# A change to a kernel

A Trainium2 kernel in raw Bass. Each change is traced through the code before it is run; then its result is given, and at the end why.

## The inputs

From the reference program:

~~~python
D_MODEL = 1024
BATCH = 1
SEQ = 256
DEPTH = 1
ATT_Q_HEADS = 8
ATT_KV_HEADS = 2
ATT_HEAD_DIM = 64
WINDOW = 128
ATT_BLOCK = 128
GLA_HEADS = 4
GLA_DK = 64
GLA_DV = 128
GLA_GATE_RANK = 16
GLA_GATE_NORMALIZER = 16.0
GLA_CHUNK = 64
N_EXPERTS = 32
TOP_K = 4
D_EXPERT = 1024
SWIGLU_LIMIT = 7.0
SWIGLU_ALPHA = 1.702
MOE_BLOCK = 128
NORM_EPS = 1e-6
ATT_WIDTH = ATT_Q_HEADS * ATT_HEAD_DIM
ATT_KV_WIDTH = ATT_KV_HEADS * ATT_HEAD_DIM
GLA_K_WIDTH = GLA_HEADS * GLA_DK
GLA_V_WIDTH = GLA_HEADS * GLA_DV
MIX_WIDTH = ATT_WIDTH + GLA_V_WIDTH
IN_SPLITS = (ATT_WIDTH, ATT_KV_WIDTH, ATT_KV_WIDTH, GLA_K_WIDTH, GLA_K_WIDTH, GLA_V_WIDTH, GLA_V_WIDTH, GLA_GATE_RANK)
IN_WIDTH = 2 * ATT_WIDTH + 2 * ATT_KV_WIDTH + 2 * GLA_K_WIDTH + 2 * GLA_V_WIDTH + GLA_GATE_RANK - ATT_WIDTH
HEAD_DIM = 64
NSA_HEADS = 4
NSA_W = NSA_HEADS * HEAD_DIM
NSA_CMP_LEN = 32
NSA_CMP_STRIDE = 16
NSA_CMP_HIDDEN = 256
NSA_SEL_BLOCK = 64
NSA_TOPN = 16
NSA_WINDOW = 512
MOBA_HEADS = 4
BIG = 1e9
def setup_inputs(seed=0):
    out = dict(first_inputs(seed))
    for name, value in second_inputs(seed + 1).items():
        if name != "x":
            out[name + "_2"] = value
    for name, value in third_inputs(seed + 2).items():
        if name != "x":
            out[name + "_3"] = value
    return out
def setup_inputs(seed=0):
    import zlib
    import numpy as np
    out = dict(_drawn_inputs(seed))
    spreads = {}
    factors = {'g_post_mix': 2.821,
     'g_post_ffn': 5.619,
     'sinks': 3.042,
     'b_mlp1': 4.62,
     'b_mlp2': 5.574,
     'c_3': 8.0,
     'w_ada_3': 8.0,
     'b_ada_3': 8.0,
     'norm1_3': 8.0,
     'norm2_3': 8.0,
     'w_in_3': 8.0,
     'w_ret_o_3': 8.0,
     'q_norm_3': 8.0,
     'kv_norm_3': 8.0,
     'w_uq_3': 8.0,
     'w_ukv_3': 8.0,
     'w_mla_o_3': 8.0,
     'w_out_3': 8.0,
     'w_grp_3': 8.0,
     'b_grp_3': 64.0,
     'w_exp_3': 8.0,
     'b_exp_3': 64.0,
     'w1_3': 8.0,
     'w3_3': 8.0,
     'w2_3': 8.0,
     'final_norm_3': 7.933}
    for name, (base, spread) in spreads.items():
        noise = np.random.default_rng([zlib.crc32(name.encode()), seed]).standard_normal(out[name].shape)
        drawn = base * np.exp(spread * noise) if base else spread * noise
        out[name] = __import__('jax').numpy.asarray(drawn.astype(out[name].dtype))
    for name, factor in factors.items():
        out[name] = (out[name] * factor).astype(out[name].dtype)
    return out
~~~

## The kernel

This version passes the check below. Parts that the changes do not touch are left out, as marked.

~~~python
from contextlib import ExitStack
import numpy as np
import concourse.bass as bass
from concourse import mybir
F32 = mybir.dt.float32
ALU = mybir.AluOpType
ACT = mybir.ActivationFunctionType
AX = mybir.AxisListType
P = 128
S = 256
NT = S // P
D = 1024
KT = D // P
# ... lines 14 to 18 left out
CONVW = 31
FF2 = 4096
SLOTS = 3
SLAB = 4096
BANK = 512
# ... lines 24 to 27 left out
PASSES = E1 + TOP1 * S // C1
# ... lines 29 to 38 left out
BLK, PART = 16, 4
NBLK, NPART = S // BLK, BLK // PART
# ... lines 41 to 52 left out
    first, end, first_slab, release, product, slab = {}, {}, {}, [], 0, 0
# ... lines 54 to 60 left out
        end[name] = product
# ... lines 62 to 82 left out
    before = np.broadcast_to((e[None, :] < e[:, None]).reshape(1, -1), (P, 1024))
# ... lines 84 to 110 left out
def build(nc, I, out, rel_scratch, dbg=None):
    first, end, first_slab, release = product_plan()
    landed = landed_plan()
    with ExitStack() as ctx:
        def sb(name, shape):
            return ctx.enter_context(nc.sbuf_tensor(name, shape, F32))
        def sem(name):
            return ctx.enter_context(nc.semaphore(name))
# ... lines 119 to 121 left out
        HTY = sb("HTY", [P, SLAB])
        HT = HTY[:, 0:KT * S].rearrange("p (k s) -> p k s", k=KT)
        Y = HTY[:, KT * S:].rearrange("p (a d) -> p a d", a=NT)
# ... lines 125 to 133 left out
        ident = sb("ident", [P, P])
# ... lines 135 to 147 left out
        scr = sb("scr", [P, 13312])
        ps = ctx.enter_context(nc.psum_tensor("ps", [P, 8, BANK], F32))
        def shaped(v, shape):
            names = "abcd"[:len(shape)]
            if len(shape) == 1:
                return v
            return v.rearrange(f"p ({' '.join(names)}) -> p {' '.join(names)}",
                               **{k: s for k, s in zip(names, shape)})
        def carve(base, *shape):
            n = int(np.prod(shape))
            assert base + n <= 13312, (base, shape)
            return shaped(scr[:, base:base + n], shape)
# ... lines 160 to 175 left out
        relv = Y[0:8, 1, 0:BANK]
        onehot = Y[0:33, 1, BANK:2 * BANK]
        slab_landed = [sem(f"slab_landed{i}") for i in range(SLOTS)]
        product_ready, product_free = sem("product_ready"), sem("product_free")
        consts_landed, first_landed = sem("consts_landed"), sem("first_landed")
        vec_landed = [sem(f"vec_landed{i}") for i in range(GVSLOTS)]
        vec_used = sem("vec_used")
        zeros_ready = sem("zeros_ready")
        rel_stored, rel_landed = sem("rel_stored"), sem("rel_landed")
        moe1_params_landed = sem("moe1_params_landed")
        block2_params_landed, tables_landed, before_landed = sem("block2_params"), sem("tables"), sem("before_landed")
        x_landed, stored = sem("x_landed"), sem("stored")
        dve_step, act_step = sem("dve_step"), sem("act_step")
        var_ready, std_ready = sem("var_ready"), sem("std_ready")
        cond_ready, h1_ready, abs_ready, glog_ready, loglog_ready = (sem(n) for n in (
            "cond_ready", "h1_ready", "abs_ready", "glog_ready", "loglog_ready"))
        mix_ready, h2_ready, route_shift, route_exp, gates_ready = (sem(n) for n in (
            "mix_ready", "h2_ready", "route_shift", "route_exp", "gates_ready"))
        m1 = {n: sem("m1_" + n) for n in (
# ... lines 195 to 197 left out
        m1_up = [sem(f"m1_up{b}") for b in range(2)]
        m1_landed = [sem(f"m1_landed{i}") for i in range(6)]
        m3 = {n: sem("m3_" + n) for n in (
# ... lines 201 to 208 stand in the diff
            "ret_scores", "ret_decayed", "ret_out", "ret_copied", "ret_ready", "mlarope_ready"))
        ret_gated, merge_ready, u2_ready, final_ready, mla_ready, convsilu_ready = (sem(n) for n in (
            "ret_gated", "merge_ready", "u2_ready", "final_ready", "mla_ready", "convsilu_ready"))
        att = {n: sem("att_" + n) for n in (
            "scores", "scores_read", "shift", "probs", "turned", "turned_copied", "out", "out_read", "sink")}
        lin = {n: sem("lin_" + n) for n in (
            "cum", "qdiff", "qexp", "queries", "kexp", "keys", "keys_used", "ddiff", "dexp", "sub", "diag", "diag_used", "tiles",
# ... lines 216 to 222 stand in the diff
        GA, GZ, GL, CUM = carve(4352, S), carve(4608, 2, S), carve(5120, 2, S), carve(5632, 2, S)
        b1row = scr[:, 0:BANK]
        b2row = scr[0:E1, 2560:3584]
# ... lines 226 to 233 left out
        gatesT = scr[0:E1, 3776:4032]
# ... lines 235 to 239 left out
        cmp1, cmp2, before = carve(9664, 32, 32), carve(10688, 32, 32), carve(11776, 32, 32)
        SEL, PROD = carve(512, PASSES, E1), shaped(MOD[:, 0, 0:PASSES // 2 * E1], (PASSES // 2, E1))
        m1_slabs = [shaped(ring[:, j, :], (KT, BANK)) for j in range(3)] + [
            MOD[:, 1:5, :].rearrange("p m (h n) -> p (m h) n", h=2), shaped(HTY[:, :], (KT, BANK)), carve(9216, KT, BANK)]
# ... lines 244 to 250 stand in the diff
        KS = shaped(HTY[:, 0:1536], (3, 2, S))
        Q2, QM = carve(0, 2, S), carve(512, 2, S)
# ... lines 253 to 257 left out
        cmp_b1 = [scr[32 * (kv + 1):32 * (kv + 1) + 1, 13056:13312] for kv in range(2)]
        cw2, pww = carve(12288, 2, 2, 64), carve(12544, 2, S)
# ... lines 260 to 266 stand in the diff
        HG_KD, LQ2 = carve(0, 2, 2, S), carve(1024, 2, NBLK, BLK)
        HG_AT = carve(1824, 4, S), carve(3520, 4, P)
        FFT = carve(0, 32, S)
        RQ, RK = carve(0, 8, S), carve(2048, 8, S)
        RV, RG = carve(4096, NT, D), carve(6144, NT, D)
# ... lines 272 to 275 left out
        MG1, MG2 = carve(0, NT, D), MOD[:, 0:2, :]
        QNT, QPE, KNT, VV = carve(0, 8, S), carve(2048, 2, 4, S), carve(4096, 8, S), carve(9472, NT, D)
        YM = carve(0, NT, D)
# ... lines 279 to 283 left out
        PT3, GSUB, GJOB = scr[0:C, 1280:1536], carve(1536, SUBS, PG3), carve(1560, TURNS)
        GE3 = carve(1600, NT, (ROUNDS * G3 + 1) * PG3)
        zero_row = scr[0:1, 1824:2336]
        XG3, hT3 = carve(5120, KT, C), carve(5888, 2, 4 * C)
        sil3, aS3 = carve(6656, 2, F3), carve(7168, 2, F3)
        YS3, PICK3 = scr[0:C, 7680:8704], carve(8704, NT, 2 * C)
        m3_slabs = [shaped(v.rearrange("p k n -> p (k n)"), (2, KT, F3)) for v in m1_slabs[0:4]] + [
            shaped(v.rearrange("p k n -> p (k n)"), (4, D)) for v in m1_slabs[4:]]
# ... lines 292 to 304 left out
        n_window, n_nsa = 4, 8
        def bias_of(u, pair):
# ... lines 307 to 314 left out
            return m[:, k0:S].unsqueeze(1).to_broadcast([P, 2, nk])
# ... lines 316 to 331 left out
        lin_diag = ps[:, 7, S:S + 8 * PART].rearrange("p (t h i) -> p t h i", t=NT, h=4)
# ... lines 333 to 339 left out
        def _(sp):
# ... lines 341 to 347 left out
            def load(s, dst, src):
                sp.dma_start(dst, src).then_inc(slab_landed[s % SLOTS], 16)
            def column_slabs(w, bounds, view=kpn):
                for lo, hi in zip(bounds, bounds[1:]):
                    s = slab()
                    load(s, slot(s, KT, hi - lo), view(w[:, lo:hi]))
# ... lines 354 to 360 stand in the diff
                return ap.rearrange("(p k) n -> p k n", k=KT)
            wide = list(range(0, 6 * D + 1, BANK))
# ... lines 363 to 403 left out
            for grp in range(2):
# ... lines 405 to 407 left out
                for half in range(2):
                    dst = shaped(ring[:, s % SLOTS, 2304:3072], (3, 4, 64))[:, :, :, 32 * half:32 * half + 32]
                    c = P + 32 * (1 - half)
                    for k in range(3):
                        load(s, dst[:, k], pe_cols[:, k, 4 * grp:4 * grp + 4, c:c + 32])
# ... lines 413 to 448 left out
        def _(pool):
            n = [0]
            def const(dst, src):
                n[0] += 1
                pool.dma_start(dst, src).then_inc(consts_landed, 16)
# ... lines 454 to 523 left out
            pool.wait_ge(m1["sum"], 1)
            pool.dma_start(cw2, I["nsa_cmp_w2_2"][0].rearrange("a (c p) n -> p a c n", p=P)).then_inc(block2_params_landed, 16)
            pool.dma_start(pww, kpn(I["conv_pw_w_2"][0])).then_inc(block2_params_landed, 16)
# ... lines 527 to 533 stand in the diff
            pool.dma_start(decay, I["c_decay"].rearrange("p (h s) -> p h s", h=4)).then_inc(tables_landed, 16)
            pool.dma_start(ropes, I["c_ropes"].rearrange("p (h s) -> p h s", h=4)).then_inc(tables_landed, 16)
# ... lines 536 to 540 left out
        def _(pe):
# ... lines 542 to 556 left out
            def turn(src, ready=None):
                for a in range(NT):
                    if ready is not None:
                        pe.wait_ge(ready, a + 1)
                    for half in range(2):
                        b = bank()
                        for k in range(4):
                            mm = pe.transpose(b[:, P * k:P * (k + 1)], src[:, a, P * (4 * half + k):P * (4 * half + k + 1)],
                                              ident[:, :])
# ... lines 566 to 585 left out
            def col(w, c, n=P):
                return lambda k: w[:, k, c:c + n]
            def twice(w, c):
                return col(w, c, 64), col(w, c, 64)
# ... lines 590 to 596 left out
            def modulation(name, j, i):
                at = i - (4 if name == "ada1b" else 0)
                s = first_slab[name] + at
                weights(s)
                w = slot(s, KT, BANK)
                b = bank()
                for k in range(KT):
# ... lines 604 to 618 stand in the diff
                kind, t, grp, _, _ = units[u]
                q = {"window": Q1[:, 2 * grp + pair, :] if kind == "window" else None, "cmp": Q2[:, pair, :],
# ... lines 621 to 642 left out
            def attend(u):
# ... lines 644 to 647 left out
                for kt in range(-(-nk // P)):
                    n = min(P, nk - P * kt)
                    for h in range(4):
                        mm = pe.transpose(ps[0:n, 6 + kt, P * h:P * (h + 1)], sP[:, h, P * kt:P * kt + n], ident[:, :])
# ... lines 652 to 662 left out
            def attention(u0, u1, between=lambda i: None):
                scores(u0)
                for u in range(u0, u1):
                    if u + 1 < u1:
                        scores(u + 1)
                    between(u - u0)
                    attend(u)
            def linear_attention(n, KDb, LDb, AT, v, dv):
                pe.wait_ge(att["out_read"], n_window + n_nsa * n)
                pe.wait_ge(lin["sub"], n + 1)
                for b in range(1, NPART):
                    for tile in range(NT):
                        for pair in range(2):
                            o = lin_off(b, tile)[:, 64 * pair:64 * (pair + 1)].rearrange("p (h t) -> p h t", h=2)
                            pe.matmul(o, KS[:, b - 1, pair, P * tile:P * (tile + 1)], QS[:, pair, b - 1, :, 32 * tile:32 * (tile + 1)],
                                      start=True, stop=True)
                pe.wait_ge(lin["diag"], n + 1)
                for tile in range(NT):
                    for pair in range(2):
                        for i in range(PART):
                            mm = pe.matmul(lin_diag[:, tile, 2 * pair:2 * pair + 2, i], LDb[:, pair, i, P * tile:P * (tile + 1)],
                                           heads2[:, :], start=True, stop=True)
                mm.then_inc(lin["diag_used"], 1)
                pe.wait_ge(lin["queries"], n + 1)
                for i in range(NBLK):
                    pe.wait_ge(lin["keys"], NBLK * n + i + 1)
                    for tile in range(1 if i < P // BLK else 2):
                        for pair in range(2):
                            if tile == 0:
                                o = ps[:, 4 + pair, :].rearrange("p (h t) -> p h t", h=2)[:, :, BLK * i:BLK * (i + 1)]
                            else:
                                o = ps[:, 6, :].rearrange("p (h t) -> p h t", h=4)[
                                    :, 2 * pair:2 * pair + 2, BLK * i - P:BLK * (i + 1) - P]
                            mm = pe.matmul(o, KDb[:, i % 2, pair, P * tile:P * (tile + 1)], QD[:, pair, i, :, :],
                                           start=True, stop=True)
                    mm.then_inc(lin["keys_used"], 1)
                pe.wait_ge(lin["merged"], n + 1)
                for a in range(NT):
                    for h in range(4):
                        for kt in range(a + 1):
                            w = AT[0][:, h, P * a:P * (a + 1)] if kt == 0 else AT[1][:, h, :]
                            mm = pe.matmul(ps[:, 4 + a, h * dv:(h + 1) * dv], w, v[:, kt, h * dv:(h + 1) * dv],
                                           start=kt == 0, stop=kt == a)
                mm.then_inc(lin["out"], 1)
# ... lines 707 to 868 left out
            pe.wait_ge(x1_ready, 1)
            pe.wait_ge(block2_params_landed, 96)
# ... lines 871 to 899 left out
            pe.wait_ge(blocks_ready, 1)
# ... lines 901 to 929 left out
            pe.wait_ge(conv_ready, 1)
# ... lines 931 to 1158 left out
        def _(act):
# ... lines 1160 to 1162 left out
            def step(ins):
                ins.then_inc(act_step, 1)
                steps[0] += 1
                act.wait_ge(act_step, steps[0])
            def product():
                g = done[0]
                act.wait_ge(product_ready, g + 1)
                done[0] += 1
                return ps[:, g % PBANKS, :]
            def read(dst, src, func=ACT.Copy, **kw):
                act.activation(dst, src, func, **kw).then_inc(product_free, 1)
# ... lines 1174 to 1184 left out
            def wide(dst, func=ACT.Copy):
                for i in range(2):
                    for a in range(NT):
                        b = product()
                        read(dst[:, a, BANK * i:BANK * (i + 1)], b, func)
            def diagonal(b, first_slot, n):
# ... lines 1191 to 1198 stand in the diff
                    kind, t, grp, nk, _ = units[u]
                    st = att_stat[u % 2]
                    act.wait_ge(att["shift"], u + 1)
                    if u >= 1:
                        act.wait_ge(att["turned"], u)
                    if kind == "window":
                        act.activation(st["sink"], st["sink"], ACT.Exp)
                    for h in range(4):
                        ins = act.activation(sP[:, h, 0:nk], sS[:, h, 0:nk], ACT.Exp, bias=st["shift"][:, h:h + 1],
                                             accum_out=st["sum"][:, h:h + 1])
                    ins.then_inc(att["probs"], 1)
                    between(u - u0)
                    act.wait_ge(att["turned"], u + 1)
                    if u >= 1:
                        act.wait_ge(att["out"], u)
                    kts = -(-nk // P)
                    n = min(nk, P)
                    act.activation(sPT[0:n, 0:kts, :, :].rearrange("p k h q -> p k (h q)"), ps[0:n, 6:6 + kts, :], ACT.Copy)\
                        .then_inc(att["turned_copied"], 1)
            def within_blocks(n, LDb):
                act.wait_ge(lin["ddiff"], n + 1)
                act.activation(LQS, LQS, ACT.Exp)
                for b in range(1, NPART):
# ... lines 1222 to 1232 stand in the diff
                        act.wait_ge(lin["keys_used"], NBLK * n + i - 1)
                    for pair in range(2):
                        ins = act.activation(KDb[:, i % 2, pair, 0:BLK * i], cum[:, pair, 0:BLK * i], ACT.Exp,
                                             bias=cum[:, pair, BLK * i - 1:BLK * i], scale=-1.0)
                    ins.then_inc(lin["kexp"], 1)
                act.wait_ge(lin["out"], n + 1)
                for a in range(NT):
                    act.activation(dst[:, a, :], ps[:, 4 + a, 0:4 * dv], ACT.Copy).then_inc(lin["read"], 1)
            def log_sigmoid_part(dst, src):
                step(act.activation(dst, src, ACT.Abs))
                step(act.activation(dst, dst, ACT.Exp, scale=-1.0))
                act.activation(dst, dst, ACT.Ln, bias=1.0).then_inc(loglog_ready, 1)
            act.wait_ge(first_landed, 16 * n_first)
# ... lines 1246 to 1252 stand in the diff
            act.wait_ge(product_free, end["rel"])
            act.dma_start(rel_scratch, relv).then_inc(rel_stored, 16)
# ... lines 1255 to 1260 left out
            read(GQ[:, :, :], two(product()), scale=0.125)
# ... lines 1262 to 1271 left out
            log_sigmoid_part(GL[:, :, :], GZ[:, :, :])
            for i in range(4):
# ... lines 1274 to 1285 stand in the diff
            root(2)
            root(2)
# ... lines 1288 to 1305 left out
            def gate(n, b):
                act.wait_ge(m1["glu"], 2 * n + b + 1)
                act.activation(sig[:, b, :], glu[:, b, :], ACT.Sigmoid, scale=1.702).then_inc(m1["sig"], 1)
# ... lines 1309 to 1336 left out
            for a in range(NT):
                act.activation(Y[:, a, :].rearrange("p (c n) -> p c n", c=2), ps[:, 4 + 2 * a:6 + 2 * a, :], ACT.Copy)\
# ... lines 1339 to 1341 left out
            read(convw[:, :, 0:CONVW], two(product(), 32)[:, :, 0:CONVW])
# ... lines 1343 to 1348 left out
            act.activation(GN[:, :, :], b[:, :, 64:76], ACT.Sigmoid)
# ... lines 1350 to 1353 left out
            read(CA[:, :, CONVW - 1:], two(product()))
            read(CG[:, :, :], two(product()), ACT.Sigmoid)
            read(QH[:, :, :], two(product()))
# ... lines 1357 to 1362 stand in the diff
                read(CMID[64:64 + NCMP, kv, :], b[64:64 + NCMP, 0:P], ACT.Gelu_apprx_tanh)
            read(CHID[:, :, :, :], product()[:, 0:2 * P].rearrange("p (a c n) -> p a c n", a=2, c=2)[:, :, :, 0:NCMP])
            b = product()
# ... lines 1366 to 1385 stand in the diff
            root(2)
            turned()
# ... lines 1388 to 1405 left out
            for h in range(4):
                act.wait_ge(ret_out, h + 1)
                act.activation(Y[:, :, S * h:S * (h + 1)], two(ps[:, 6 + h % 2, :]), ACT.Copy).then_inc(ret_copied, 1)
            root(8)
            wide(MG1, ACT.Sigmoid)
            wide(MG2, ACT.Sigmoid)
# ... lines 1412 to 1425 left out
            attention(n_window + n_nsa, len(units))
# ... lines 1427 to 1481 left out
        def _(dve):
# ... lines 1483 to 1485 left out
            def step(ins):
                ins.then_inc(dve_step, 1)
                steps[0] += 1
                dve.wait_ge(dve_step, steps[0])
            def tell(ins, signal, value):
                ins.then_inc(signal, 1)
                dve.wait_ge(signal, value)
# ... lines 1493 to 1577 left out
            def finish(u):
# ... lines 1579 to 1592 left out
                dst = Y[:, t, at:at + 4 * width].rearrange("p (h d) -> p h d", h=4)
                add = kind in ("sel", "win")
                tell(dve.tensor_tensor(ONSA if add else dst, o, st["inv"].unsqueeze(2).to_broadcast([P, 4, width]), ALU.mult),
                     att["out_read"], u + 1)
                if add:
                    step(dve.tensor_tensor(dst, dst, ONSA, ALU.add))
            def attention(u0, u1, between=lambda i: None):
                shift(u0)
                for u in range(u0, u1):
                    if u + 1 < u1:
                        shift(u + 1)
                    between(u - u0)
                    finish(u)
            def within_blocks(n, q, k, cum, LDb):
                c5 = cum.rearrange("p c (b t j) -> p c b t j", t=NPART, j=PART)
                q4, k4 = (x.rearrange("p c (b i) -> p c b i", i=BLK) for x in (q, k))
                before_part = [KS[:, b - 1].rearrange("p c (b i) -> p c b i", i=BLK)[:, :, :, 0:PART * b] for b in range(1, NPART)]
                c4 = cum.rearrange("p c (b i) -> p c b i", i=BLK)
                shape = [P, PART, S // PART, PART]
                def later(x, pair):
                    return x[:, pair, :].rearrange("p (g i) -> p i g", i=PART).unsqueeze(3).to_broadcast(shape)
                def earlier(x, pair):
                    return x[:, pair, :].unsqueeze(1).to_broadcast([P, PART, S])
                ld4 = [LDb[:, pair].rearrange("p i (g s) -> p i g s", s=PART) for pair in range(2)]
                def parts_before():
                    for pair in range(2):
                        v = c5[:, pair].rearrange("p b t j -> p t b j")
                        step(dve.tensor_tensor(LQS[:, pair], v[:, 1:], v[:, 0:NPART - 1, :, PART - 1:].to_broadcast([P, 3, NBLK, PART]),
                                               ALU.subtract))
                    step(dve.memset(KS, 0.0))
                    for b in range(1, NPART):
                        step(dve.tensor_tensor(before_part[b - 1], c4[:, :, :, PART * b - 1:PART * b].to_broadcast([P, 2, NBLK, PART * b]),
                                               c4[:, :, :, 0:PART * b], ALU.subtract))
                def within_part():
                    for pair in range(2):
                        step(dve.tensor_tensor(ld4[pair], later(cum, pair), earlier(cum, pair).rearrange("p i (g s) -> p i g s", s=PART),
                                               ALU.subtract))
                    tell(dve.tensor_scalar(LDb, LDb, 0.0, None, ALU.min), lin["ddiff"], n + 1)
                def weigh_parts_before():
                    step(dve.memset(QS, 0.0))
                    dve.wait_ge(lin["dexp"], n + 1)
                    for h in range(2):
                        for pair in range(2):
                            rows_ = slice(64 * h, 64 * h + 64)
                            qs = QS[rows_, pair, :, h, :].rearrange("p t (b j) -> p t b j", j=PART)
                            qb = q4[rows_, pair].rearrange("p b (t j) -> p t b j", j=PART)[:, 1:]
                            step(dve.tensor_tensor(qs, qb, LQS[rows_, pair], ALU.mult))
                    for b in range(1, NPART):
                        ins = dve.tensor_tensor(before_part[b - 1], before_part[b - 1], k4[:, :, :, 0:PART * b], ALU.mult)
                        step(ins) if b < NPART - 1 else tell(ins, lin["sub"], n + 1)
                def weigh_within_part():
                    for pair in range(2):
                        step(dve.tensor_tensor(ld4[pair], ld4[pair], later(q, pair), ALU.mult))
# ... lines 1646 to 1652 stand in the diff
                    ins = dve.tensor_tensor(LQb[:, pair, 1:, :], c4[:, pair, 1:, :],
                                            c4[:, pair, 0:NBLK - 1, BLK - 1:BLK].to_broadcast([P, NBLK - 1, BLK]), ALU.subtract)
                    if pair == 0:
# ... lines 1656 to 1664 stand in the diff
                dve.wait_ge(lin["qexp"], n + 1)
                for h in range(2):
                    for pair in range(2):
                        rows_ = slice(64 * h, 64 * h + 64)
                        ins = dve.tensor_tensor(QD[rows_, pair, :, h, :], q4[rows_, pair, :, :], LQb[rows_, pair, :, :], ALU.mult)
# ... lines 1670 to 1673 left out
                for i in range(1, NBLK):
                    dve.wait_ge(lin["kexp"], (NBLK - 1) * n + i)
                    kd = KDb[:, i % 2, :, 0:BLK * i]
# ... lines 1677 to 1679 left out
                for tile in range(NT):
                    a = AT[tile][:, :, 0:P]
                    shape = [P, 4, P // PART, PART]
                    step(dve.tensor_tensor(a.rearrange("p h (g j) -> p h g j", j=PART), lin_diag[:, tile].unsqueeze(2).to_broadcast(shape),
                                           diag.rearrange("p (g j) -> p g j", j=PART).unsqueeze(1).to_broadcast(shape), ALU.mult))
                    a5 = a.rearrange("p h (b t j) -> p t h b j", t=NPART, j=PART)
                    for b in range(1, NPART):
                        step(dve.tensor_tensor(OFFS, lin_off(b, tile).rearrange("p (h b j) -> p h b j", h=4, j=PART),
                                               same[:, :].unsqueeze(1).unsqueeze(3).to_broadcast([P, 4, P // BLK, PART]), ALU.mult))
                        step(dve.tensor_tensor(a5[:, b], a5[:, b], OFFS, ALU.add))
                for pair in range(2):
                    o = ps[:, 4 + pair, :].rearrange("p (h t) -> p h t", h=2)
                    a = AT[0][:, 2 * pair:2 * pair + 2, :]
                    step(dve.tensor_tensor(a[:, :, 0:P], a[:, :, 0:P], o[:, :, 0:P], ALU.add))
                    step(dve.tensor_copy(a[:, :, P:S], o[:, :, P:S]))
                tell(dve.tensor_tensor(AT[1], AT[1], ps[:, 6, :].rearrange("p (h t) -> p h t", h=4), ALU.add),
                     lin["merged"], n + 1)
            def log_sigmoid_sums(n, z, part, cum, factor):
                dve.wait_ge(loglog_ready, n)
                for c in range(2):
                    ins = dve.scalar_tensor_tensor(part[:, c, :], z[:, c, :], 0.0, part[:, c, :], ALU.min, ALU.subtract)
                    if c == 0:
                        step(ins)
                tell(ins, log_ready, 1) if n == 2 else step(ins)
                if factor != 1.0:
                    step(dve.tensor_scalar(part, part, factor, None, ALU.mult))
                for c in range(2):
                    step(dve.tensor_tensor_scan(cum[:, c, :], ones[:, :], part[:, c, :], 0.0, ALU.mult, ALU.add))
# ... lines 1708 to 1712 left out
            def ranks(dst, v, groups, n, c1, c2, order):
                shape = [P, groups, n, n] if groups > 1 else [P, n, n]
                ax = 2 if groups > 1 else 1
                other, own = v.unsqueeze(ax).to_broadcast(shape), v.unsqueeze(ax + 1).to_broadcast(shape)
                o = order[:, 0:n, 0:n]
                if groups > 1:
                    o = o.unsqueeze(1).to_broadcast(shape)
# ... lines 1720 to 1723 left out
                step(dve.tensor_reduce(dst, c1, AX.X, ALU.add))
# ... lines 1725 to 1732 left out
            pieces = within_blocks(0, GQ[:, :, :], GK[:, :, :], CUM[:, :, :], GLA_LD)
# ... lines 1734 to 1794 left out
            shape = [P, PASSES // 2, E1]
            halves = [slice(0, PASSES // 2), slice(PASSES // 2, PASSES)]
            for half in halves:
                number = iota[:, half].unsqueeze(2).to_broadcast(shape)
                step(dve.tensor_tensor(SEL[:, half], number, ESTART.unsqueeze(1).to_broadcast(shape), ALU.is_ge))
                step(dve.tensor_tensor(PROD, number, through.unsqueeze(1).to_broadcast(shape), ALU.is_lt))
                step(dve.tensor_tensor(SEL[:, half], SEL[:, half], PROD, ALU.mult))
            def selected(dst, v):
                for half in halves:
                    step(dve.tensor_tensor(PROD, SEL[:, half], v.unsqueeze(1).to_broadcast(shape), ALU.mult))
                    step(dve.tensor_reduce(dst[:, half], PROD, AX.X, ALU.add))
# ... lines 1806 to 1840 left out
            add_gated_norm(Y, 5, m1["sum_read"], NT)
            dve.sem_inc(x1_ready, 1)
# ... lines 1843 to 1845 left out
            for kv in range(2):
                for r in range(2):
                    for jh in range(2):
                        hs = slice(64 * r, 64 * r + 64)
                        ins = dve.tensor_tensor(
                            BLOCKS[hs, kv, 8 * jh:8 * jh + 8, :], kct[hs, kv, :, jh:jh + NCMP, r],
                            cmp_pe[hs, kv, 8 * jh:8 * jh + 8].unsqueeze(2).to_broadcast([64, 8, NCMP]), ALU.add)
                        if kv + r + jh < 3:
# ... lines 1854 to 1862 stand in the diff
                    for c in range(2):
                        ins = dve.scalar_tensor_tensor(CACC[:, c, :], CA[:, c, k:k + S], convw[:, c, k:k + 1], CACC[:, c, :],
                                                       ALU.mult, ALU.add)
                        if k + c < CONVW:
                            step(ins)
# ... lines 1868 to 1873 stand in the diff
            inverse_roots(NT, 1e-5)
            for a in range(NT):
# ... lines 1876 to 1886 stand in the diff
            for a in range(NT):
                oa = o[:, a, :].rearrange("p (h d) -> p h d", h=4)
                step(dve.tensor_tensor(oa, oa, rstd[:, 4 * a:4 * a + 4].unsqueeze(2).to_broadcast([P, 4, 64]), ALU.mult))
# ... lines 1890 to 1902 left out
            for i, r in enumerate((RQ, RK)):
                dve.wait_ge(product_free, end["u1T"] + 4 * (i + 1))
                x1, x2 = r[:, 0:8:2, :], r[:, 1:8:2, :]
                cos, sin = (ropes[:, i, :].unsqueeze(1).to_broadcast([P, 4, S]) for i in range(2))
# ... lines 1907 to 1912 left out
                step(ins) if r is RQ else tell(ins, rope_ready, 1)
# ... lines 1914 to 1935 left out
            for a in range(NT):
                for h in range(4):
                    moments(Y[:, a, S * h:S * (h + 1)], 4 * a + h)
            inverse_roots(8, 1e-6)
            for a in range(NT):
                for h in range(4):
                    yh = Y[:, a, S * h:S * (h + 1)]
                    center_scale(yh, yh, 4 * a + h)
            tell(dve.tensor_tensor(Y[:, :, :], Y[:, :, :], RG[:, :, :], ALU.mult), ret_ready, 1)
# ... lines 1945 to 1947 left out
            for j in range(2):
                step(dve.tensor_tensor(QPE[:, j, :, :], QPE[:, j, :, :],
                                       ropes[:, 2 + j, :].unsqueeze(1).to_broadcast([P, 4, S]), ALU.mult))
            tell(dve.tensor_tensor(QPE[:, 0, :, :], QPE[:, 0, :, :], QPE[:, 1, :, :], ALU.add), mlarope_ready, 1)
            attention(n_window + n_nsa, len(units))
# ... lines 1953 to 2073 left out
~~~

## The check

Each version is built for the chip and then run in the instruction-level simulator with its race detector on. The run must end, and the outputs must be finite and agree with the reference within bounds. A version can fail by a data race, a semaphore race, a deadlock, NaN or inf, wrong values, a read of memory that it has not written, or a refusal by the build. The simulator fills memory that was never written with NaN and refuses most reads of bytes that still belong to an earlier tile. The race detector takes semaphore waits and drains, with what follows from them, as order. Queue order serves between TensorE's matmuls and transposes, except in the row-tile case below; on another engine it does not order a compute instruction's write after an earlier compute instruction's read, whatever the distance. It also counts as data races, when nothing orders them, two engines on one PSUM bank and 32-partition quadrant, reads included; two matmuls from different row tiles of one tiling mode into one bank and quadrant; and two Pool instructions in which different Q7 cores both read or both write the same 16 partitions, the cores being counted from each operand's start partition. A wait on an engine's compute instruction covers its earlier compute instructions. Most reads of SBUF or PSUM bytes last written under another tensor's name are refused, padding included.

## Change 1, to the kernel above

~~~diff
--- before.py
+++ after.py
@@ -201,8 +201,8 @@
             "rounds", "pick", "pick_back", "gather", "gather_read", "gates", "up", "sil", "hidden", "turn", "turn_read",
             "used", "down_read", "back", "back_read", "scatter", "sum", "sum_read", "zero", "step")}
         m3_landed = [sem(f"m3_landed{i}") for i in range(6)]
-        x1_ready, blocks_ready, conv_ready, convln_ready, keep_ready, log_ready = (sem(n) for n in (
-            "x1_ready", "blocks_ready", "conv_ready", "convln_ready", "keep_ready", "log_ready"))
+        x1_ready, blocks_ready, conv_gated, conv_ready, convln_ready, keep_ready, log_ready = (sem(n) for n in (
+            "x1_ready", "blocks_ready", "conv_gated", "conv_ready", "convln_ready", "keep_ready", "log_ready"))
         y2_ready, relu_ready, x2_ready, u1_ready, cq_ready, rope_ready = (sem(n) for n in (
             "y2_ready", "relu_ready", "x2_ready", "u1_ready", "cq_ready", "rope_ready"))
         ret_scores, ret_decayed, ret_out, ret_copied, ret_ready, mlarope_ready = (sem(n) for n in (
@@ -216,7 +216,8 @@
             "merged", "out", "read")}
         sS, sP, sPT = carve(6400, 4, S), carve(7424, 4, S), carve(8448, 2, 4, P)
         BIASR, BIASCR, flip = carve(6400, 8, S), carve(8448, NT, 4, NCMP), carve(8704, P)
-        ada_bias, ada_quarters = scr[0:6 * D // P, 6144:6144 + P], carve(6272, P)
+        ada_bias = [scr[0:6 * D // P, col:col + P] for col in (6144, 5120)]
+        ada_quarters = carve(6272, P), carve(5248, P)
         Q1, AV = carve(0, 4, S), carve(1024, NT, P)
         GQ, GK = carve(1280, 2, S), carve(1792, 2, S)
         GVV, GG = carve(2304, NT, BANK), carve(3328, NT, BANK)
@@ -244,7 +245,7 @@
         GLA_KD = carve(10496, 2, 2, S)
         LQ = carve(6400, 2, NBLK, BLK)
         GLA_AT = carve(12032, 4, S), carve(4608, 4, P)
-        GLA_LD, HG_LD = carve(10496, 2, PART, S), carve(5120, 2, PART, S)
+        GLA_LD, HG_LD = carve(10496, 2, PART, S), carve(5376, 2, PART, S)
         flat_h = H.rearrange("p a d -> p (a d)")
         QS, LQS = shaped(flat_h[:, 0:768], (2, 3, 2, NBLK * PART)), shaped(flat_h[:, 768:1152], (2, 3, NBLK, PART))
         OFFS = shaped(flat_h[:, 1152:1280], (4, P // BLK, PART))
@@ -260,7 +261,7 @@
         convrow = scr[0:CONVW, 13056:13312]
         convw = carve(2944, 2, 32)
         CA, CG, CACC = carve(3520, 2, CONVW - 1 + S), carve(4096, 2, S), carve(4608, 2, S)
-        CTOK, CSIL = carve(5120, NT, S), carve(5632, 2, S)
+        CTOK, CSIL = carve(3520, NT, S), carve(4608, 2, S)
         QH, FH, IH, GH = carve(9472, 2, S), carve(9984, 2, S), carve(10496, NT, S), carve(11008, NT, S)
         HCUM, HLOG = carve(11520, 2, S), carve(4096, 2, S)
         ONSA = carve(12032, 4, 64)
@@ -354,7 +355,7 @@
             with nc.allow_non_contiguous_dma("short vectors"):
                 for dst, src in ((cvec[:, 0, :], I["c"][0].rearrange("(p k) -> p k", k=KT)),
                                  (cvec[:, 1, :], I["c_3"][0].rearrange("(p k) -> p k", k=KT)),
-                                 (ada_bias, I["b_ada"][0].rearrange("(n c) -> n c", c=P)), (ident[:, :], I["c_ident"])):
+                                 (ada_bias[0], I["b_ada"][0].rearrange("(n c) -> n c", c=P)), (ident[:, :], I["c_ident"])):
                     sp.dma_start(dst, src).then_inc(first_landed, 16)
             sp.dma_start(X[:, :, :], I["x"][0].rearrange("(a p) n -> p a n", p=P)).then_inc(x_landed, 16)
             def ada_view(ap):
@@ -527,7 +528,7 @@
             pool.dma_start(convrow, I["conv_dw_w_2"][0]).then_inc(block2_params_landed, 16)
             for kv in range(2):
                 pool.dma_start(cmp_b1[kv], I["nsa_cmp_b1_2"][0][kv:kv + 1, :]).then_inc(block2_params_landed, 16)
-            pool.dma_start(ada_bias, I["b_ada_3"][0].rearrange("(n c) -> n c", c=P)).then_inc(block2_params_landed, 16)
+            pool.dma_start(ada_bias[1], I["b_ada_3"][0].rearrange("(n c) -> n c", c=P)).then_inc(block2_params_landed, 16)
             vector(6)
             vector(7)
             pool.wait_ge(mix_ready, 2)
@@ -604,15 +605,15 @@
                     for t in range(4):
                         pe.matmul(b[32 * t:32 * (t + 1), 0:P], csil[:, j, k:k + 1].to_broadcast([P, 32]), w[:, k, P * t:P * (t + 1)],
                                   start=k == 0, stop=False)
-                n = ada_bias.shape[0]
+                n = ada_bias[j].shape[0]
                 for t in range(4):
-                    mm = pe.matmul(b[32 * t:32 * (t + 1), 0:P], ident[0:n, 4 * i + t:4 * i + t + 1].to_broadcast([n, 32]), ada_bias,
+                    mm = pe.matmul(b[32 * t:32 * (t + 1), 0:P], ident[0:n, 4 * i + t:4 * i + t + 1].to_broadcast([n, 32]), ada_bias[j],
                                    start=False, stop=True)
                 close(mm)
                 pe.wait_ge(product_free, done[0])
                 b = bank()
                 for t in range(4):
-                    mm = pe.matmul(b[:, P * t:P * (t + 1)], ident[:, 32 * t:32 * t + 1].to_broadcast([P, P]), ada_quarters,
+                    mm = pe.matmul(b[:, P * t:P * (t + 1)], ident[:, 32 * t:32 * t + 1].to_broadcast([P, P]), ada_quarters[j],
                                    start=True, stop=True)
                 close(mm)
             def queries_of(u, pair):
@@ -1191,8 +1192,8 @@
                 v = b[:, 0:S * n].rearrange("p (c n) -> p c n", c=n)
                 act.activation(BD[0:64, first_slot:first_slot + n, 0, :], v[0:64], ACT.Copy)
                 read(BD[64:P, first_slot:first_slot + n, 1, :], v[64:P])
-            def modulation(i):
-                read(ada_quarters, product()[:, 0:P])
+            def modulation(j, i):
+                read(ada_quarters[j], product()[:, 0:P])
                 read(MOD.rearrange("p m d -> p (m d)")[:, BANK * i:BANK * (i + 1)], product())
             def attention(u0, u1, between=lambda i: None):
                 for u in range(u0, u1):
@@ -1222,11 +1223,9 @@
                     kb = KS[:, b - 1].rearrange("p c (b i) -> p c b i", i=BLK)[:, :, :, 0:PART * b]
                     act.activation(kb, kb, ACT.Exp)
                 act.activation(LDb, LDb, ACT.Exp).then_inc(lin["dexp"], 1)
-            def linear_attention(n, cum, LQb, KDb, LDb, dst, dv):
+            def linear_attention(n, cum, LQb, KDb, dst, dv):
                 act.wait_ge(lin["qdiff"], n + 1)
                 act.activation(LQb, LQb, ACT.Exp).then_inc(lin["qexp"], 1)
-                if LDb is not None:
-                    within_blocks(n, LDb)
                 act.wait_ge(lin["queries"], n + 1)
                 for i in range(1, NBLK):
                     if i >= 2:
@@ -1246,7 +1245,7 @@
             act.activation(csil[:, :, :], cvec[:, :, :], ACT.Silu).then_inc(cond_ready, 1)
             root(2)
             for i in range(4):
-                modulation(i)
+                modulation(0, i)
             act.wait_ge(consts_landed, 16 * n_consts)
             b = product()
             read(relv, b[0:8, :])
@@ -1274,12 +1273,12 @@
                 read(BIAS[:, 2 * i:2 * i + 2, :], two(product()))
             read(BIASC[:, :, :, :].rearrange("p t h n -> p (t h n)"), product()[:, 0:NT * 4 * NCMP])
             def rest_of_modulation(i):
-                modulation(4 + 2 * i)
-                modulation(5 + 2 * i)
+                modulation(0, 4 + 2 * i)
+                modulation(0, 5 + 2 * i)
                 if i == 1:
                     within_blocks(0, GLA_LD)
             attention(0, n_window, rest_of_modulation)
-            linear_attention(0, CUM, LQ[:, :, :, :], GLA_KD, None, Y[:, :, BANK:], P)
+            linear_attention(0, CUM, LQ[:, :, :, :], GLA_KD, Y[:, :, BANK:], P)
             root(8)
             turned()
             wide(H)
@@ -1357,6 +1356,11 @@
             read(FH[:, :, :], two(product()))
             read(IH[:, :, :], two(product()))
             read(GH[:, :, :], two(product()), ACT.Sigmoid)
+            act.wait_ge(conv_gated, 1)
+            act.wait_ge(product_free, end["in2"])
+            log_sigmoid_part(HLOG[:, :, :], FH[:, :, :])
+            act.wait_ge(log_ready, 1)
+            act.activation(FH[:, :, :], FH[:, :, :], ACT.Sigmoid, scale=-1.0).then_inc(keep_ready, 1)
             for kv in range(2):
                 b = product()
                 act.activation(CMID[0:NCMP, kv, :], b[0:NCMP, 0:P], ACT.Gelu_apprx_tanh)
@@ -1366,20 +1370,18 @@
             act.activation(KC[0:64, 0, :], b[0:64, 0:NCMP], ACT.Copy)
             read(KC[64:P, 1, :], b[64:P, 0:NCMP])
             read(VC[0:NCMP, :], product()[0:NCMP, 0:64])
-            attention(n_window, n_window + n_nsa, modulation)
+            attention(n_window, n_window + n_nsa, lambda i: modulation(1, i))
             for i in range(n_nsa, 12):
-                modulation(i)
+                modulation(1, i)
+                if i == 10:
+                    within_blocks(1, HG_LD)
             read(CTOK[:, :, :], two(product()))
             root(2)
             act.wait_ge(convln_ready, 1)
             act.activation(CTOK[:, :, :], CTOK[:, :, :], ACT.Silu).then_inc(convsilu_ready, 1)
             read(CSIL[:, :, :], two(product()))
             read(Y[:, :, 512:768], two(product()))
-            act.wait_ge(product_free, end["pw2"])
-            log_sigmoid_part(HLOG[:, :, :], FH[:, :, :])
-            act.wait_ge(log_ready, 1)
-            act.activation(FH[:, :, :], FH[:, :, :], ACT.Sigmoid, scale=-1.0).then_inc(keep_ready, 1)
-            linear_attention(1, HCUM, LQ2[:, :, :, :], HG_KD, HG_LD, Y[:, :, 768:], 64)
+            linear_attention(1, HCUM, LQ2[:, :, :, :], HG_KD, Y[:, :, 768:], 64)
             root(8)
             turned()
             wide(H)
@@ -1646,7 +1648,7 @@
                         ins = dve.tensor_tensor(LDb[:, pair], LDb[:, pair], earlier(k, pair), ALU.mult)
                         step(ins) if pair == 0 else tell(ins, lin["diag"], n + 1)
                 return parts_before, within_part, weigh_parts_before, weigh_within_part
-            def linear_attention(n, q, k, cum, LQb, KDb, AT, pieces=()):
+            def linear_attention(n, q, k, cum, LQb, KDb, AT):
                 c4 = cum.rearrange("p c (b i) -> p c b i", i=BLK)
                 step(dve.tensor_copy(LQb[:, :, 0, :], c4[:, :, 0, :]))
                 for pair in range(2):
@@ -1656,9 +1658,7 @@
                         step(ins)
                 tell(ins, lin["qdiff"], n + 1)
                 q4 = q.rearrange("p c (b i) -> p c b i", i=BLK)
-                for piece in pieces:
-                    piece()
-                if not pieces:
+                if n == 0:
                     dve.wait_ge(lin["diag_used"], n + 1)
                 for i in range(2):
                     step(dve.memset(KDb[:, i, :, :], 0.0))
@@ -1854,9 +1854,10 @@
                             step(ins)
             tell(ins, blocks_ready, 1)
             step(dve.memset(CA[:, :, 0:CONVW - 1], 0.0))
-            step(dve.tensor_tensor(CA[:, :, CONVW - 1:], CA[:, :, CONVW - 1:], CG[:, :, :], ALU.mult))
+            tell(dve.tensor_tensor(CA[:, :, CONVW - 1:], CA[:, :, CONVW - 1:], CG[:, :, :], ALU.mult), conv_gated, 1)
             for c in range(2):
                 step(dve.tensor_scalar(CACC[:, c, :], CA[:, c, 0:S], convw[:, c, 0:1], conv_bias[:, c:c + 1], ALU.mult, ALU.add))
+            log_sigmoid_sums(2, FH, HLOG[:, :, :], HCUM, 1.0)
             def taps(i):
                 each = -(-(CONVW - 1) // n_nsa)
                 for k in range(1 + each * i, min(CONVW, 1 + each * (i + 1))):
@@ -1868,6 +1869,10 @@
                         else:
                             tell(ins, conv_ready, 1)
             attention(n_window, n_window + n_nsa, taps)
+            parts_before, within_part, weigh_parts_before, weigh_within_part = within_blocks(
+                1, QH[:, :, :], FH[:, :, :], HCUM[:, :, :], HG_LD)
+            parts_before()
+            within_part()
             dve.wait_ge(product_free, end["convT"])
             for a in range(NT):
                 moments(CTOK[:, a, :], a)
@@ -1876,11 +1881,10 @@
                 center_scale(CTOK[:, a, :], CTOK[:, a, :], a)
             step(dve.tensor_tensor(CTOK[:, :, :], CTOK[:, :, :], both(conv_g), ALU.mult))
             tell(dve.tensor_tensor(CTOK[:, :, :], CTOK[:, :, :], both(conv_b), ALU.add), convln_ready, 1)
-            log_sigmoid_sums(2, FH, HLOG[:, :, :], HCUM, 1.0)
             dve.wait_ge(keep_ready, 1)
-            dve.wait_ge(product_free, end["pw2"])
-            pieces = within_blocks(1, QH[:, :, :], FH[:, :, :], HCUM[:, :, :], HG_LD)
-            linear_attention(1, QH[:, :, :], FH[:, :, :], HCUM[:, :, :], LQ2, HG_KD, HG_AT, pieces)
+            weigh_parts_before()
+            weigh_within_part()
+            linear_attention(1, QH[:, :, :], FH[:, :, :], HCUM[:, :, :], LQ2, HG_KD, HG_AT)
             dve.wait_ge(lin["read"], 4)
             o = Y[:, :, 768:]
             head_rms(o, 64)
~~~

### Trace

1. The hunks in order.
- Semaphores: `conv_gated` is added.
- `ada_bias` and `ada_quarters` become pairs: [0] at scr 6144 and 6272, [1] at 5120 and 5248.
- `HG_LD` moves from 5120 to 5376. `CTOK` moves 5120→3520 and `CSIL` 5632→4608.
- The SP and Pool loads go to `ada_bias[0]` and `[1]`. PE and ACT `modulation` take index j.
- ACT `linear_attention` loses `LDb`, and call sites follow.
- ACT: `log_sigmoid_part` for FH and the `keep_ready` Sigmoid move to just after the GH read. `within_blocks(1, HG_LD)` goes after modulation 10.
- DVE `linear_attention` loses `pieces` and, before the `KDb` memset, waits `diag_used` only for n == 0.
- DVE: the CA×CG product signals `conv_gated`. `log_sigmoid_sums(2)` comes before the NSA attention, `parts_before` and `within_part` after it. The wait on `end["pw2"]` is dropped.

2. Columns. `ada_bias[1]` is 5120–5248 on rows 0–47, and `ada_quarters[1]` is 5248–5376. `HG_LD` has 2·4·256 = 2048 columns, 5376–7424. It stops where `sP` (7424) starts, and overlaps `sS` (6400–7424) entirely. `CTOK` is 3520–4032, inside `CA` (3520–4092) and identical to `HG_AT[1]`. `CSIL` is 4608–5120, identical to `CACC`. `HLOG` (4096–4608) is `CG`, as before. Each alias needs an order.

3. Do `ada_bias[1]` and its wait still agree? Pool issues cw2, pww, convrow, two cmp_b1 and this load: 6·16 = 96, matching `pe.wait_ge(block2_params_landed, 96)`. Rows 0–47 by 128 columns are all written, and the matmul uses `n = 48`. The old block-1 tenant, `GL` (5120–5632), ends long before `m1["sum"]`. Tenants in left-out scr lines cannot be seen. Among the printed names, CACC ends at 5120 and CTOK and CSIL have been moved off. No printed overwrite occurs before modulation 11.

4. `ada_quarters[1]`: ACT writes it with `read(...)`, incrementing `product_free`. PE waits `product_free, done[0]` before the four matmuls that use it. The next ACT write follows a later `product()`, whose `product_ready` comes from a later PE instruction, so the earlier PE reads are covered. ACT calls with j = 0 for block 1 and j = 1 for the NSA lambda and the 8–11 loop. PE's `csil[:, j]` already carries j. Their PE call lines are left out, but c and c_3 are indices 0 and 1.

5. Does the early `HLOG` write hit a live `CG`? DVE's last CG read is the multiply that increments `conv_gated`; ACT waits `conv_gated, 1` before the Abs into HLOG. ACT's own earlier CG and FH writes are covered by `act.wait_ge(product_free, end["in2"])`. Could that wait hang? The reads of CA through GH precede it. The products after it (CMID, CHID, KC, VC) depend on `blocks_ready`, a later PE wait. The plan lines are left out, but the name `in2` denotes the projection, so its products end at GH on the printed order.

6. Does the early log section form a cycle? DVE: blocks, `blocks_ready`, CA memset, multiply (`conv_gated` = 1), two CACC starts, then `loglog_ready` ≥ 2. ACT: `conv_gated`, Abs, Exp, Ln (`loglog_ready` 1→2), then `log_ready`. DVE: two min-subtract operations, the second telling `log_ready` = 1. ACT then overwrites FH with Sigmoid, after DVE's reads of FH, and sets `keep_ready` = 1. DVE's block and gate work needs only ACT reads placed before the wait. The chain runs forward. PE merely fills its banks meanwhile.

7. HCUM (11520–12032) is now filled before the attention. Neighbours are GH ending at 11520 and ONSA starting at 12032. `before` (11776) belongs to routing with cmp1 at 9664, which QH and FH already overwrite. After the scan HLOG is dead. The taps write only CACC and read CA, so HCUM survives to `within_blocks(1)`.

8. `HG_LD` over `sS`: DVE writes it in `within_part` after `attention` returns. For the last unit, u = 11, ACT reads sS before `probs`; then comes PE turn, `turned_copied`, PE out, and DVE's `finish`, which reads that output. ACT's four Exp reads are therefore complete through the chain. Modulations 8–11, still running, touch 5120–5376 only, which explains the shift by 256.

9. `parts_before` memsets KS in HTY 0–1536, and writes LQS in H 768–1152. HT's readers are the in2 matmuls, and their results were read before the attention. QS (H 0–768) is memset later by the same engine with `step`. Block 1's PE reads of KS and QS ended before its `lin["out"]`. No printed H or HT reader lies between the NSA attention and `wide(H)`.

10. ACT `within_blocks(1)` waits `ddiff` ≥ 2 after modulation 10. DVE supplies it with `tell` after the attention without needing modulations. A wait on DVE's instruction covers the earlier LQS and KS writes. ACT then sets `dexp` = 2, does modulation 11 and reads CTOK. DVE meanwhile waits `end["convT"]`, fed by PE after `conv_ready`, which taps set: each = 4, trips k = 1–4, 17–20 at the fifth, and 29–30 at the eighth; k = 30, c = 1 takes the `tell`. No cycle.

11. CTOK over CA: ACT writes CTOK after convT's `product_ready`, which follows `conv_ready`, which follows the last CA read. CSIL over CACC: CSIL is read after the product from the silu'd CTOK, later in PE order than convT's CACC transposes. Both close.

12. What did the dropped `end["pw2"]` wait protect on DVE? First, `weigh_parts_before` writes QS, KS, and `weigh_within_part` writes HG_LD: no CTOK or CSIL there now. FH is guarded by `keep_ready`, and ACT's exps by `dexp` = 2. Next, LQ2 (1024–1536) and the HG_KD memset (0–1024) run before pw2 may finish. They lie over Q2 and QM, whose score matmuls ended with the attention; pw2 reads CSIL and pww (12544–13056). Disjoint.

13. `HG_AT[1]` over CTOK is the sharpest alias: PE may not yet have transposed CTOK when DVE passes `convln_ready`. AT is written after `dve.wait_ge(lin["qexp"], 2)`. ACT sets that after `read(CSIL...)` and `read(Y[:, :, 512:768]...)`, and those reads need PE products formed after the CTOK transposes. `qexp` therefore covers the CTOK and CSIL reads. Closed.

14. The `diag_used` wait for n = 0 protects GLA_KD (10496) against GLA_LD (10496). HG_KD (0–1024) and HG_LD (5376) are disjoint, so n = 1 needs none before its memset. PE's waits in `linear_attention` (`out_read` 12, `sub` 2, `diag` 2, `queries` 2, `keys` up to 32, `merged` 2) all still have their increments. PE's PSUM order is untouched; banks 4–7 are reused only after `out_read`. Later writers of 7168–7424 belong to block 3, after `merged`.

15. Call shapes: ACT calls pass six arguments to six parameters, and DVE passes seven to seven. The block-1 DVE call is left out; its old form had `pieces` defaulted, since the ACT side passed None.

16. No fault follows from the printed lines. The riskiest new access is `HG_AT[1]` on CTOK without the pw2 wait, closed by `dve.wait_ge(lin["qexp"], n + 1)`. The remaining doubt is an unseen tenant of 5120–5376 between `m1["sum"]` and modulation 11. The forecast is a pass.

Verdict before the run: it passes the check (chance of passing: 79 in 100).

### Result

The version passed the check.

## Why change 1 passed

A near version failed with a data race:

~~~text
RaceCondition: Single-core race (core 0)
WRITE(scr) without proper synchronization with prior op READ(scr) which is PE instruction #4191, but this WRITE is only synchronized with PE instructions through #4155.
Prior Instruction I-2810 :  PE Matmult out=[dt.float32@ps_set+393216:[[4096, 32], [1, 128]]] in=[dt.float32@scr_set+6144:[[13312, 48], [1, 128]], dt.float32@ident_set+35:[[128, 48], [0, 32]]] start_tensor_calc=False stop_tensor_calc=True tile_size=(64, 32) tile_position=(0, 96)  update:S[product_ready]++1
[cut]
~~~

From that version to this one (the hunks that bear on the fault; 3 others are left out):

~~~diff
--- before.py
+++ after.py
@@ -217,5 +217,6 @@
         sS, sP, sPT = carve(6400, 4, S), carve(7424, 4, S), carve(8448, 2, 4, P)
         BIASR, BIASCR, flip = carve(6400, 8, S), carve(8448, NT, 4, NCMP), carve(8704, P)
-        ada_bias, ada_quarters = scr[0:6 * D // P, 6144:6144 + P], carve(6272, P)
+        ada_bias = [scr[0:6 * D // P, col:col + P] for col in (6144, 5120)]
+        ada_quarters = carve(6272, P), carve(5248, P)
         Q1, AV = carve(0, 4, S), carve(1024, NT, P)
         GQ, GK = carve(1280, 2, S), carve(1792, 2, S)
@@ -528,5 +529,5 @@
             for kv in range(2):
                 pool.dma_start(cmp_b1[kv], I["nsa_cmp_b1_2"][0][kv:kv + 1, :]).then_inc(block2_params_landed, 16)
-            pool.dma_start(ada_bias, I["b_ada_3"][0].rearrange("(n c) -> n c", c=P)).then_inc(block2_params_landed, 16)
+            pool.dma_start(ada_bias[1], I["b_ada_3"][0].rearrange("(n c) -> n c", c=P)).then_inc(block2_params_landed, 16)
             vector(6)
             vector(7)
@@ -605,7 +606,7 @@
                         pe.matmul(b[32 * t:32 * (t + 1), 0:P], csil[:, j, k:k + 1].to_broadcast([P, 32]), w[:, k, P * t:P * (t + 1)],
                                   start=k == 0, stop=False)
-                n = ada_bias.shape[0]
+                n = ada_bias[j].shape[0]
                 for t in range(4):
-                    mm = pe.matmul(b[32 * t:32 * (t + 1), 0:P], ident[0:n, 4 * i + t:4 * i + t + 1].to_broadcast([n, 32]), ada_bias,
+                    mm = pe.matmul(b[32 * t:32 * (t + 1), 0:P], ident[0:n, 4 * i + t:4 * i + t + 1].to_broadcast([n, 32]), ada_bias[j],
                                    start=False, stop=True)
                 close(mm)
@@ -613,5 +614,5 @@
                 b = bank()
                 for t in range(4):
-                    mm = pe.matmul(b[:, P * t:P * (t + 1)], ident[:, 32 * t:32 * t + 1].to_broadcast([P, P]), ada_quarters,
+                    mm = pe.matmul(b[:, P * t:P * (t + 1)], ident[:, 32 * t:32 * t + 1].to_broadcast([P, P]), ada_quarters[j],
                                    start=True, stop=True)
                 close(mm)
@@ -1192,6 +1193,6 @@
                 act.activation(BD[0:64, first_slot:first_slot + n, 0, :], v[0:64], ACT.Copy)
                 read(BD[64:P, first_slot:first_slot + n, 1, :], v[64:P])
-            def modulation(i):
-                read(ada_quarters, product()[:, 0:P])
+            def modulation(j, i):
+                read(ada_quarters[j], product()[:, 0:P])
                 read(MOD.rearrange("p m d -> p (m d)")[:, BANK * i:BANK * (i + 1)], product())
             def attention(u0, u1, between=lambda i: None):
@@ -1370,7 +1371,7 @@
             read(KC[64:P, 1, :], b[64:P, 0:NCMP])
             read(VC[0:NCMP, :], product()[0:NCMP, 0:64])
-            attention(n_window, n_window + n_nsa, modulation)
+            attention(n_window, n_window + n_nsa, lambda i: modulation(1, i))
             for i in range(n_nsa, 12):
-                modulation(i)
+                modulation(1, i)
                 if i == 10:
                     within_blocks(1, HG_LD)
~~~

The tightest place is `within_part()`, which now runs on DVE after `attention(n_window, n_window + n_nsa, taps)` and `parts_before()`, while modulations 8 to 11 may not yet be done. It writes `HG_LD`, `carve(5376, 2, PART, S)`, columns 5376–7424.

Nothing orders DVE behind those modulations there: its last tie to PE comes from the final `finish`. What keeps it safe is disjoint columns: `ada_bias[1]` at 5120–5248 and `ada_quarters[1]` at 5248–5376 end exactly where `HG_LD` begins. `ada_bias[0]` at 6144 lies inside `HG_LD`, but the printed j = 1 path no longer uses it.

The near version kept one `ada_bias` at 6144 and one `ada_quarters` at 6272, both inside the first pair's half, 5376–6400. Its message names a PE read at `scr_set+6144` over 48 partitions with `ident_set+35`. Since 35 = 4·8 + 3, that is the bias matmul of modulation 8, t = 3, the first modulation after the attention. The write was ordered with PE only through #4155, the read being #4191. The writer is not named; likely it is `within_part`'s first subtraction. The checker's rule decides: a write needs a wait covering an earlier read by another engine. The quarters were exposed likewise, a pair that no run names.

On a chip. No chip run of this version is shown, and a pass in the simulator leaves that open.

The trace in hindsight. The forecast was right. Step 8 decided it, with step 2's bounds: the modulation buffers stop at 5376. Step 8's "touch 5120–5376 only" is false beyond `scr`: `modulation` also writes `MOD`, and PE reads `csil`, `ident` and the weight slot. Step 12's "They lie over Q2 and QM" is false for `LQ2`: Q2 and QM fill 0–1024, so only `HG_KD` lies there; `LQ2` is 1024–1536. Step 14's "Later writers of 7168–7424 belong to block 3" passes over `FFT`, 0–8192, whose writes are not printed. Steps 3, 5 and 15 rested partly on left-out lines: tenants of 5120–5376, the value of `end["in2"]`, the DVE block-1 call. The pass settles, for the simulator, the tenant doubt in step 16.

To carry over. When a scratch write moves ahead of work still running on other engines, compare its column range with every buffer that work still reads or writes; without a covering wait the ranges must be disjoint on any partitions they share.
